# A change to a kernel

A Trainium2 kernel in Tile for eight cores. Each change is traced through the code before it is run; then its result is given, and at the end why.

## The reference

~~~python
import math
import jax, jax.numpy as jnp
from jax import lax
import numpy as np
D_MODEL = 2048
BATCH = 1
SEQ = 256
DEPTH = 1
CHUNK = 64
EPS = 1e-6
MIX_WIDTH = D_MODEL
RET_HEAD_DIM = 128
RET_WIDTH = MIX_WIDTH // 2
RET_HEADS = RET_WIDTH // RET_HEAD_DIM
ROPE_BASE = 10000.0
SWA_HEAD_DIM = 64
SWA_WIDTH = MIX_WIDTH - RET_WIDTH
SWA_HEADS = SWA_WIDTH // SWA_HEAD_DIM
SWA_GQA_RATIO = 8
SWA_KV_HEADS = SWA_HEADS // SWA_GQA_RATIO
SWA_WINDOW = 128
WINDOW_CHUNKS = SWA_WINDOW // CHUNK
RET_COLS = 4 * RET_WIDTH
SWA_Q_COLS = SWA_HEADS * SWA_HEAD_DIM
SWA_KV_COLS = SWA_KV_HEADS * SWA_HEAD_DIM
SWA_COLS = SWA_Q_COLS + 2 * SWA_KV_COLS
IN_COLS = RET_COLS + SWA_COLS
D_FF = ((8 * D_MODEL // 3 + 255) // 256) * 256
CONV_WIDTH = 3
NEG_INF = -1e30
kernel_name = "hybrid_retention_swa_sink_convglu"
def rms_norm(x, g):
    xf = x.astype(jnp.float32)
    y = xf * lax.rsqrt(jnp.mean(xf * xf, axis=-1, keepdims=True) + EPS)
    return (y * g.astype(jnp.float32)).astype(x.dtype)
def rotary(x, pos):
    d = x.shape[-1]
    half = d // 2
    inv_freq = ROPE_BASE ** (-jnp.arange(half, dtype=jnp.float32) / half)
    ang = pos[:, None] * inv_freq[None, :]
    cos = jnp.cos(ang)[None, :, None, :]
    sin = jnp.sin(ang)[None, :, None, :]
    xf = x.astype(jnp.float32)
    x1, x2 = xf[..., :half], xf[..., half:]
    return jnp.concatenate([x1 * cos - x2 * sin, x1 * sin + x2 * cos], axis=-1).astype(x.dtype)
def retention(q, k, v, g, gn_gain):
    B, T, H, d = q.shape
    NC = T // CHUNK
    log_gamma = jnp.log1p(-jnp.exp2(-5.0 - jnp.arange(H, dtype=jnp.float32)))
    idx = jnp.arange(CHUNK, dtype=jnp.float32)
    decay_intra = jnp.exp(log_gamma[:, None, None] * jnp.abs(idx[:, None] - idx[None, :]))
    decay_q = jnp.exp((idx[:, None] + 1.0) * log_gamma[None, :])
    decay_k = jnp.exp((CHUNK - 1.0 - idx)[:, None] * log_gamma[None, :])
    decay_chunk = jnp.exp(CHUNK * log_gamma)
    qc = q.reshape(B, NC, CHUNK, H, d)
    kc = k.reshape(B, NC, CHUNK, H, d)
    vc = v.reshape(B, NC, CHUNK, H, d)
    s = jnp.einsum('bnqhd,bnkhd->bnhqk', qc, kc) * decay_intra[None, None]
    o_intra = jnp.einsum('bnhqk,bnkhe->bnqhe', s, vc)
    def step(S, inp):
        qi, ki, vi = inp
        o = jnp.einsum('bqhd,bhde->bqhe', qi, S) * decay_q[None, :, :, None]
        S = S * decay_chunk[None, :, None, None] + jnp.einsum(
            'bkhd,bkhe->bhde', ki * decay_k[None, :, :, None], vi)
        return S, o
    S0 = jnp.zeros((B, H, d, d), jnp.float32)
    xs = (jnp.moveaxis(qc, 1, 0), jnp.moveaxis(kc, 1, 0), jnp.moveaxis(vc, 1, 0))
    _, o_inter = lax.scan(step, S0, xs)
    o = (o_intra + jnp.moveaxis(o_inter, 0, 1)).astype(jnp.float32).reshape(B, T, H, d)
    mu = jnp.mean(o, axis=-1, keepdims=True)
    var = jnp.mean(jnp.square(o - mu), axis=-1, keepdims=True)
    on = ((o - mu) * lax.rsqrt(var + EPS)).reshape(B, T, H * d) * gn_gain.astype(jnp.float32)
    return (jax.nn.silu(g.astype(jnp.float32)) * on).astype(q.dtype)
def swa_sink_attention(q, k, v, sinks):
    B, T, Hq, d = q.shape
    Hkv = k.shape[2]
    G = Hq // Hkv
    NC = T // CHUNK
    W = WINDOW_CHUNKS
    qc = q.reshape(B, NC, CHUNK, Hkv, G, d)
    kc = k.reshape(B, NC, CHUNK, Hkv, d)
    vc = v.reshape(B, NC, CHUNK, Hkv, d)
    pad = ((0, 0), (W - 1, 0), (0, 0), (0, 0), (0, 0))
    kp = jnp.pad(kc, pad)
    vp = jnp.pad(vc, pad)
    kb = jnp.concatenate([kp[:, j:j + NC] for j in range(W)], axis=2)
    vb = jnp.concatenate([vp[:, j:j + NC] for j in range(W)], axis=2)
    key_chunk = jnp.arange(NC)[:, None] - (W - 1) + (jnp.arange(W * CHUNK) // CHUNK)[None, :]
    valid = key_chunk >= 0
    s = jnp.einsum('bnqhgd,bnkhd->bhgnqk', qc, kb).astype(jnp.float32) * (d ** -0.5)
    s = jnp.where(valid[None, None, None, :, None, :], s, NEG_INF)
    sink = sinks.astype(jnp.float32).reshape(Hkv, G)[None, :, :, None, None, None]
    m = jnp.maximum(jnp.max(s, axis=-1, keepdims=True), sink)
    p = jnp.exp(s - m)
    denom = jnp.sum(p, axis=-1, keepdims=True) + jnp.exp(sink - m)
    pn = (p / denom).astype(v.dtype)
    o = jnp.einsum('bhgnqk,bnkhd->bnqhgd', pn, vb)
    return o.reshape(B, T, Hq * d)
def causal_depthwise_conv(a, w, b):
    F = a.shape[-1]
    y = lax.conv_general_dilated(
        a, w.reshape(CONV_WIDTH, 1, F).astype(a.dtype),
        window_strides=(1,), padding=[(CONV_WIDTH - 1, 0)],
        dimension_numbers=('NWC', 'WIO', 'NWC'), feature_group_count=F)
    return y + b
def setup_float32(seed: int = 0) -> dict:
    key = jax.random.key(0)
    ks = jax.random.split(key, 13)
    f32 = jnp.float32
    nrm = lambda k, shape: jax.random.normal(k, shape, f32)
    return {
        "x": nrm(ks[0], (BATCH, SEQ, D_MODEL)),
        "ln1": 1.0 + 0.02 * nrm(ks[1], (DEPTH, D_MODEL)),
        "w_in": nrm(ks[2], (DEPTH, D_MODEL, IN_COLS)) * D_MODEL ** -0.5,
        "b_swa": 0.02 * nrm(ks[3], (DEPTH, SWA_COLS)),
        "ret_gn": 1.0 + 0.02 * nrm(ks[4], (DEPTH, RET_WIDTH)),
        "sinks": nrm(ks[5], (DEPTH, SWA_HEADS)),
        "w_out": nrm(ks[6], (DEPTH, MIX_WIDTH, D_MODEL)) * MIX_WIDTH ** -0.5,
        "ln2": 1.0 + 0.02 * nrm(ks[7], (DEPTH, D_MODEL)),
        "w_ffn_in": nrm(ks[8], (DEPTH, D_MODEL, 2 * D_FF)) * D_MODEL ** -0.5,
        "conv_w": nrm(ks[9], (DEPTH, CONV_WIDTH, D_FF)) * CONV_WIDTH ** -0.5,
        "conv_b": 0.02 * nrm(ks[10], (DEPTH, D_FF)),
        "w_ffn_out": nrm(ks[11], (DEPTH, D_FF, D_MODEL)) * D_FF ** -0.5,
        "ln_f": 1.0 + 0.02 * nrm(ks[12], (D_MODEL,)),
    }
def reference_float32(x, ln1, w_in, b_swa, ret_gn, sinks, w_out, ln2, w_ffn_in, conv_w, conv_b, w_ffn_out, ln_f):
    B, T, _ = x.shape
    pos = jnp.arange(T, dtype=jnp.float32)
    for l in range(DEPTH):
        h = rms_norm(x, ln1[l])
        p = h @ w_in[l]
        rq, rk, rv, rg = jnp.split(p[..., :RET_COLS], 4, axis=-1)
        sp = p[..., RET_COLS:] + b_swa[l]
        sq = sp[..., :SWA_Q_COLS]
        sk = sp[..., SWA_Q_COLS:SWA_Q_COLS + SWA_KV_COLS]
        sv = sp[..., SWA_Q_COLS + SWA_KV_COLS:]
        rq = rotary(rq.reshape(B, T, RET_HEADS, RET_HEAD_DIM), pos) * (RET_HEAD_DIM ** -0.5)
        rk = rotary(rk.reshape(B, T, RET_HEADS, RET_HEAD_DIM), pos)
        rv = rv.reshape(B, T, RET_HEADS, RET_HEAD_DIM)
        r_out = retention(rq, rk, rv, rg, ret_gn[l])
        s_out = swa_sink_attention(
            sq.reshape(B, T, SWA_HEADS, SWA_HEAD_DIM),
            sk.reshape(B, T, SWA_KV_HEADS, SWA_HEAD_DIM),
            sv.reshape(B, T, SWA_KV_HEADS, SWA_HEAD_DIM),
            sinks[l])
        mix = jnp.concatenate([r_out, s_out.astype(r_out.dtype)], axis=-1)
        x = x + mix @ w_out[l]
        h = rms_norm(x, ln2[l])
        u = h @ w_ffn_in[l]
        a, b = jnp.split(u, 2, axis=-1)
        a = causal_depthwise_conv(a, conv_w[l], conv_b[l])
        x = x + (jax.nn.gelu(a, approximate=False) * b) @ w_ffn_out[l]
    return rms_norm(x, ln_f)
_drawn_inputs = setup_float32
def setup_float32(seed=0):
    import zlib
    import numpy as np
    out = dict(_drawn_inputs(seed))
    spreads = {}
    factors = {'ln1': 2.961,
     'b_swa': 12.85,
     'ret_gn': 6.66,
     'sinks': 64.0,
     'ln2': 10.507,
     'conv_b': 14.99,
     'ln_f': 8.467}
    for name, (base, spread) in spreads.items():
        noise = np.random.default_rng([zlib.crc32(name.encode()), seed]).standard_normal(out[name].shape)
        drawn = base * np.exp(spread * noise) if base else spread * noise
        out[name] = __import__('jax').numpy.asarray(drawn.astype(out[name].dtype))
    for name, factor in factors.items():
        out[name] = (out[name] * factor).astype(out[name].dtype)
    return out
def setup_inputs():
    return {k: jnp.asarray(v).astype(jnp.bfloat16) for k, v in setup_float32(0).items()}
def reference(**inputs):
    out = reference_float32(**{k: v.astype(jnp.float32) for k, v in inputs.items()})
    return jax.tree.map(lambda v: v.astype(jnp.bfloat16), out)
~~~

## The kernel

This version passes the check below. Parts that the changes do not touch are left out, as marked.

~~~python
import contextlib
import ml_dtypes
import numpy as np
import concourse.bass as bass
from concourse import mybir
from concourse.kernels.custom_comms.operand import DstId, remote_transfer
from concourse.libnrt import PhysicalAddress, get_dma_mask_from_physical, logical_to_physical_core_id
ACT = mybir.ActivationFunctionType
ALU = mybir.AluOpType
AXX = mybir.AxisListType.X
BF = mybir.dt.bfloat16
F32 = mybir.dt.float32
R8 = ("core_a", "core_b", "hbm")
C8 = ("hbm", "core_a", "core_b")
EPS = 1e-6
D = 2048
KT = 16
KI = 8
FS = 704
NB = 6
GROUPS = ((0, 128), (128, 64), (192, 64))
def col_block(r):
    return (r % 2) * 4 + r // 2
# ... lines 24 to 37 left out
def _tables():
# ... lines 39 to 56 left out
    NEG = -1e30
# ... lines 58 to 63 left out
def kernel(tc, ins, outs):
# ... lines 65 to 69 left out
    dim_d = nc.inline_tensor(bf(np.concatenate([dec_np, np.tile(im_np, (8, 1))], axis=1)), name="dim_tab")
    x = ins["x"]
    w_in = ins["w_in"]
    POOL = mybir.EngineType.Pool
    SYNC = mybir.DependencyInfo(mybir.DependencyClass.Sync, mybir.DependencyReason.DATA)
    with contextlib.ExitStack() as es:
# ... lines 76 to 78 left out
        cp = es.enter_context(tc.sbuf_pool(name="consts", bufs=1))
        sp = es.enter_context(tc.sbuf_pool(name="acts", bufs=1))
        tp = es.enter_context(tc.sbuf_pool(name="tmp", bufs=2))
        pp = es.enter_context(tc.psum_pool(name="ps", bufs=1))
        def bank(i, shape, dt, name):
            return pp.tile(shape, dt, tag=f"bank{i}", name=name)
        xn = [sp.tile([128, 1024], BF, name=f"xn{h}") for h in range(2)]
        idb_t = cp.tile([128, 128], BF, name="idb")
        idb = idb_t[:]
        vec = cp.tile([8, 128], BF, name="vec")
# ... lines 89 to 92 left out
        pid_sp = nc.sync.partition_id()
        win = wp.tile([128, KI, 6, 256], BF, tag="big", name="win")
        pair = pid_sp // 2
        wsrc = w_in[0, :, 0:5120].rearrange("(k p) (g m c) -> k p g m c", p=128, m=4, c=256)
        for k in range(KI):
            if k % 2 == 0:
                (nc.sync if k else nc.scalar).dma_start(out=win[:, k : k + 2, 5, :], in_=w_in[0, 128 * k : 128 * k + 256, 5120:5376].rearrange("(k p) c -> p k c", p=128))
            nc.sync.dma_start(out=win[:, k, 0:5, :], in_=wsrc[k, :, :, bass.ds(pair, 1), :].rearrange("p g m c -> p (g m) c"))
        queue = []
        def later(dst, src):
            queue.append((dst, src))
        gate = []
        def issue(n):
            for dst, src in queue[:n]:
                d = nc.sync.dma_start(out=dst, in_=src)
                for g in gate:
                    tc.add_manual_dep(d.ins, g.ins.name, SYNC, reason="load after an exchange")
                gate.clear()
            del queue[:n]
        tf = cp.tile([128, 384], F32, name="tf")
        later(tf[:], tf_d[:, :])
        cs = tf[:, 0:256].rearrange("p (h a c) -> p h a c", h=2, a=2)
        idf = tf[:, 256:384]
        dim_t = cp.tile([128, 1028], BF, name="dim")
        dec, im = dim_t[:, 0:256], dim_t[:, 256:1028]
        later(dim_t[:], dim_d[bass.ds(pid_sp * 128, 128), :])
        masks = [im[:, 128:386].rearrange("p (a b) -> p a b", a=2), im[:, 386:772].rearrange("p (a b) -> p a b", a=2)]
        wo = wp.tile([128, KT, 256], BF, name="wo")
        wout = [(wo[:, k0 : k0 + 4, :], ins["w_out"][0, 128 * k0 : 128 * k0 + 512, :].rearrange("(k p) c -> p k c", p=128)) for k0 in range(0, 16, 4)]
        later(*wout[0])
        bsw = cp.tile([128, 256], BF, name="bsw")
        kvh = pid_sp // 4
        later(bsw[:, 0:128], ins["b_swa"][0, bass.ds(pid_sp * 128, 128)].partition_broadcast(128))
        kvb = ins["b_swa"][0, 1024:1280].rearrange("(a c) -> a c", a=2)
        later(bsw[:, 128:256].rearrange("p (a c) -> p a c", a=2), kvb[:, bass.ds(kvh * 64, 64)].partition_broadcast(128))
        snk = cp.tile([128, 2], BF, name="snk")
        later(snk[:], ins["sinks"][0, :].partition_broadcast(128))
        n_tables = len(queue)
        for w in wout[1:]:
            later(*w)
        cvw = cp.tile([4, FS], BF, name="cvw")
        l2r = cp.tile([2, 128], BF, name="l2r")
        gnr = cp.tile([1, 128], BF, name="gnr")
        lnf = cp.tile([128, 256], BF, name="lnf")
        small = [
            (gnr[:], ins["ret_gn"][0:1, :]),
            (cvw[0:3, :], ins["conv_w"][0, :, :]),
            (cvw[3:4, :], ins["conv_b"][0:1, :]),
            (l2r[:], ins["ln2"][0, :].rearrange("(k p) -> k p", p=128)),
            None,
            None,
            (lnf[:], ins["ln_f"][:].partition_broadcast(128)),
        ]
        wf = wp.tile([128, KT, 2, FS], BF, name="wf")
        for c0, c1, n in ((0, 384, 2), (384, 704, 4)):
            for k0 in range(0, 16, n):
                for ab in range(2):
                    src = ins["w_ffn_in"][0, 128 * k0 : 128 * (k0 + n), bass.ds(pid_sp * FS + (5632 * ab + c0), c1 - c0)]
                    later(wf[:, k0 : k0 + n, ab, c0:c1], src.rearrange("(k p) c -> p k c", p=128))
        first = queue[n_tables + 3 :]
        del queue[n_tables + 3 :]
        queue.extend(d or first.pop(0) for d in small)
        queue.extend(first)
        wz = cp.tile([128, 512], BF, name="wz")
        nc.vector.memset(wz[:], 0.0)
        def warm(ps, n):
            for _ in range(n):
                nc.tensor.matmul(ps, lhsT=wz[:, 0:128], rhs=wz[:, 0 : ps.shape[1]], start=True, stop=True)
        warm(bank(5, [128, 512], F32, "warm0")[:], 4)
        vt0 = cp.tile([128, 8], F32, name="vt0")
        def rsqrt_into(out, ms):
            return nc.gpsimd.tensor_tensor(out=out, in0=ms, in1=nhalf[:, 0 : ms.shape[1]], op=ALU.pow)
        ssqr = sp.tile([128, 2], F32, name="ssqr")
        prec = [sp.tile([128, 768], BF, name=f"prec{h}") for h in range(2)]
        mixall = [sp.tile([128, 8, 2, 128], BF, name=f"mixall{h}") for h in range(2)]
        hall = [sp.tile([128, 8, 2, 128], BF, name=f"hall{h}") for h in range(2)]
        sqall = [sp.tile([128, 8], F32, name=f"sqall{h}") for h in range(2)]
        gall = [[sp.tile([128, 8, 2, 128], BF, name=f"gall{h}{i}") for i in range(3)] for h in range(2)]
        fin = [sp.tile([128, 8, 256], BF, name=f"fin{h}") for h in range(2)]
        finq = [sp.tile([128, 24], F32, name=f"finq{h}") for h in range(2)]
        shared = [ssqr, *prec, *mixall, *hall, *sqall, *gall[0], *gall[1], *fin, *finq]
        cc = es.enter_context(tc.collective(replica_groups=[list(range(8))], shared_outs=[t[:] for t in shared], sems=17))
        def core_of(arm, rank):
            node = arm.logical - arm.logical % 8
            pa = PhysicalAddress.from_phys(logical_to_physical_core_id(node + rank, 0, trn_type="TRN2"))
            return pa, get_dma_mask_from_physical(arm.pa.phys, pa.phys)
        def to_partner(*sends):
            for arm in tc.SwitchCoreId([POOL], n=128):
                pa, mask = core_of(arm, arm.logical % 8 ^ 1)
                nq = bin(mask).count("1")
                for dst, src, sem in sends:
                    cc.remote_dma_fused(
                        [remote_transfer(dst_ids=[DstId(rid=pa.rid, pnc=pa.pnc)], dma_engine_mask=mask, remote_sem=cc.sems[sem].sem, src=src, dst=dst)]
                    )
            for dst, src, sem in sends:
                cc.wait_inc(cc.sems[sem], nq, acquire=[dst])
        def allgather(dst, src, sem):
            n = cc.remote_dma_broadcast_einops(dst, src, remote_sem=cc.sems[sem], repeat="R p f -> S p R f")
            cc.wait_inc(cc.sems[sem], n, acquire=[dst])
        ssq = sp.tile([128, 2], F32, name="ssq")
        xT = []
        for h in range(2):
            junk = tp.tile([128, 1024], BF, tag="junk", bufs=1, name=f"junk{h}")
            nc.scalar.activation(junk[:], xn[h][:], ACT.Square, accum_out=ssq[:, h : h + 1])
            t = sp.tile([128, KI, 128], BF, name=f"xT{h}")
            for q in range(0, KI, 4):
                ps = bank((7, 6, 5, 7)[2 * h + q // 4], [128, 4, 128], BF, f"xtp{h}{q}")
                for k in range(q, q + 4):
                    nc.tensor.transpose(ps[:, k - q, :], xn[h][:, 128 * k : 128 * k + 128], idb)
                if h == 0 and q == 0:
                    vps = bank(2, [128, 8], BF, "vps")
                    nc.tensor.transpose(vps[:], vec[:], idb[0:8, 0:8])
                    nc.vector.tensor_copy(vt0[:], vps[:])
                nc.vector.tensor_tensor(out=t[:, q : q + 4], in0=ps[:], in1=vt0[:, q : q + 4].unsqueeze(2).to_broadcast([128, 4, 128]), op=ALU.mult)
            xT.append(t)
        to_partner((ssqr[:], ssq[:], 12))
        for h in range(2):
            nc.vector.memset(fin[h][:], 0.0)
            nc.vector.memset(finq[h][:], 0.0)
        ones_b = cp.tile([128, 1], BF, name="ones_b")
        nc.vector.memset(ones_b[:], 1.0)
        ones_f = cp.tile([128, 128], F32, name="ones_f")
        nc.vector.memset(ones_f[:], 1.0)
        nhalf = cp.tile([128, 2], F32, name="nhalf")
        nc.vector.memset(nhalf[:], -0.5)
        ss1 = sp.tile([128, 2], F32, name="ss1")
        nc.vector.tensor_tensor(out=ss1[:], in0=ssq[:], in1=ssqr[:], op=ALU.add)
        ms1 = sp.tile([128, 2], F32, name="ms1")
        nc.vector.tensor_scalar(out=ms1[:], in0=ss1[:], scalar1=1.0 / D, scalar2=EPS, op0=ALU.mult, op1=ALU.add)
        rsq1 = sp.tile([128, 2], F32, name="rsq1")
        rsqrt_into(rsq1[:], ms1[:])
        rsq1h = sp.tile([128, 2], F32, name="rsq1h")
        nc.vector.tensor_scalar(out=rsq1h[:], in0=rsq1[:], scalar1=0.5, scalar2=None, op0=ALU.mult)
        rs1 = [rsq1[:, h : h + 1] for h in range(2)]
        rs1h = [rsq1h[:, h : h + 1] for h in range(2)]
        csr = []
        issue(n_tables)
        def rope_table(h):
            c = sp.tile([128, 2, 64], F32, name=f"csr{h}")
            nc.vector.tensor_scalar(out=c[:], in0=cs[:, h], scalar1=rs1[h], scalar2=None, op0=ALU.mult)
            csr.append(c)
        own = (pid_e % 2) * 128
        oth = 128 - own
        kvc = (pid_e // 4) * 64
        P1, P2, PO = [], [], []
        for h in range(2):
            PO.append(bank(3 * h, [128, 4, 128], F32, f"PO_{h}"))
            P2.append(bank(3 * h + 1, [128, 512], F32, f"P2_{h}"))
            P1.append(bank(3 * h + 2, [128, 4, 128], F32, f"P1_{h}"))
        def project(h, k):
            st, sk = k == 0, dict(skip_group_check=True)
            lt = xT[h][:, k, :]
            last = k == KI - 1
            nc.tensor.matmul(PO[h][:], lhsT=lt, rhs=win[:, k, 0:4, bass.ds(oth, 128)], start=st, stop=last)
            nc.tensor.matmul(P2[h][:, 256:384], lhsT=lt, rhs=win[:, k, 4, bass.ds(oth, 128)], start=st, stop=last, **sk)
            kv = win[:, k, 5, :].rearrange("p (a c) -> p a c", a=2)
            nc.tensor.matmul(P2[h][:, 128:256], lhsT=lt, rhs=kv[:, :, bass.ds(kvc, 64)], start=False, stop=False, **sk)
            nc.tensor.matmul(P2[h][:, 0:128], lhsT=lt, rhs=win[:, k, 4, bass.ds(own, 128)], start=False, stop=False, **sk)
        def project_own(h, k):
            nc.tensor.matmul(P1[h][:], lhsT=xT[h][:, k, :], rhs=win[:, k, 0:4, bass.ds(own, 128)], start=k == 0, stop=False, skip_group_check=True)
        psend = []
        def send(h):
            t = sp.tile([128, 768], BF, name=f"psend{h}")
            gate.append(nc.scalar.copy(t[:, 0:512], PO[h][:].rearrange("p g c -> p (g c)")))
            nc.vector.tensor_copy(t[:, 512:768], P2[h][:, 128:384])
            psend.append(t)
            if h:
                to_partner(*((prec[i][:], psend[i][:], 13 + i) for i in range(2)))
        def accumulate_swa(h):
            sk = dict(skip_group_check=True)
            nc.tensor.matmul(P2[h][:, 0:128], lhsT=idb, rhs=prec[h][:, 640:768], start=False, stop=False, **sk)
            nc.tensor.matmul(P2[h][:, 128:256], lhsT=idb, rhs=prec[h][:, 512:640], start=False, stop=True, **sk)
        def accumulate_ret(h):
            nc.tensor.matmul(P1[h][:].rearrange("p g c -> p (g c)"), lhsT=idb, rhs=prec[h][:, 0:512], start=False, stop=True, skip_group_check=True)
        vN, kT_r, kT_s, sw = [], [], [], []
        mixT = [sp.tile([128, 2, 128], BF, name=f"mixT{h}") for h in range(2)]
        p_sb = [sp.tile([128, 2, 130 + 128 * h], BF, name=f"p_sb{h}") for h in range(2)]
        nc.vector.memset(p_sb[1][:], 0.0)
        qzs = [sp.tile([128, 2, 128], BF, name=f"qz{h}") for h in range(2)]
# ... lines 272 to 274 left out
        def retention(h):
            P = P1[h][:].rearrange("p g c -> p (g c)")
            qk = P[:, 0:256].rearrange("p (a b c) -> p (a b) c", a=2, b=2)
            A = tp.tile([128, 2, 2, 64], F32, tag="rA", name=f"rA{h}")
            B = tp.tile([128, 2, 2, 64], F32, tag="rB", name=f"rB{h}")
            f4 = lambda t: t[:].rearrange("p a b c -> p (a b) c")
            nc.vector.tensor_tensor(out=f4(A), in0=qk, in1=csr[h][:, 0, :].unsqueeze(1).to_broadcast([128, 4, 64]), op=ALU.mult)
            yield "1"
            nc.vector.tensor_tensor(out=f4(B), in0=qk, in1=csr[h][:, 1, :].unsqueeze(1).to_broadcast([128, 4, 64]), op=ALU.mult)
            yield "1b"
            rot = tp.tile([128, 2, 2, 64], BF, tag="rot", name=f"rot{h}")
# ... lines 286 to 288 left out
            v = sp.tile([128, 128], BF, name=f"vN{h}")
            nc.scalar.activation(v[:], P[:, 256:384], ACT.Copy, scale=rs1[h])
            vN.append(v)
            th = tp.tile([128, 128], F32, tag="th", name=f"th{h}")
            tg = tp.tile([128, 128], F32, tag="tg", name=f"tg{h}")
# ... lines 294 to 299 left out
            qkT = sp.tile([128, 2, 128], BF, name=f"qkT{h}")
# ... lines 301 to 303 left out
            sg = tp.tile([128, 128], F32, tag="sg", name=f"sg{h}")
# ... lines 305 to 310 left out
            pt = tp.tile([128, 2, 128], BF, tag="rpt", name=f"rpt{h}")
# ... lines 312 to 318 left out
            st = tp.tile([128, 6], F32, tag="bnst", name=f"bnst{h}")
            nc.vector.bn_stats(st[:], ops[:])
            yield "8"
            mv = tp.tile([128, 2], F32, tag="bnmv", name=f"bnmv{h}")
            nc.vector.bn_aggr(mv[:], st[:])
            ve = tp.tile([128, 1], F32, tag="bnve", name=f"bnve{h}")
            nc.gpsimd.tensor_scalar(out=ve[:], in0=mv[:, 1:2], scalar1=EPS, scalar2=None, op0=ALU.add)
            rg = tp.tile([128, 1], F32, tag="bnrg", name=f"bnrg{h}")
            rsqrt_into(rg[:], ve[:])
            yield "8b"
            oc = tp.tile([128, 128], F32, tag="oc", name=f"oc{h}")
            nc.vector.scalar_tensor_tensor(out=oc[:], in0=ops[:], scalar=mv[:, 0:1], in1=sg[:], op0=ALU.subtract, op1=ALU.mult)
            yield "9"
            ro = tp.tile([128, 128], BF, tag="ro", name=f"rout{h}")
            nc.scalar.activation(ro[:], oc[:], ACT.Copy, scale=rg[:])
            yield "10"
            tp2 = bank((7, 2)[h], [128, 128], BF, f"rot2{h}")
            nc.tensor.transpose(tp2[:], ro[:], idb)
            gate.append(nc.scalar.activation(mixT[h][:, 0, :], tp2[:], ACT.Copy, scale=vt[:, 26:27]))
            yield "11"
        def swa(h):
            P = P2[h]
            s = sp.tile([128, 5, 64], BF, name=f"sw{h}")
            sv = s[:].rearrange("p a b -> p (a b)")
            nc.vector.scalar_tensor_tensor(out=sv[:, 192:320], in0=P[:, 128:256], scalar=rs1[h], in1=bsw[:, 128:256], op0=ALU.mult, op1=ALU.add)
            nc.vector.scalar_tensor_tensor(out=sv[:, 0:128], in0=P[:, 0:128], scalar=rs1[h], in1=bsw[:, 0:128], op0=ALU.mult, op1=ALU.add)
            nc.vector.tensor_copy(sv[:, 128:192], sv[:, 192:256])
            sw.append(s)
            yield "1"
            tps = bank((0, 3)[h], [128, 2, 128], BF, f"stp{h}")
            nc.tensor.transpose(tps[:, 0, :], sv[:, 0:128], idb)
            tk = bank((7, 0)[h], [128, 128], BF, f"stk{h}")
            nc.tensor.transpose(tk[:], sv[:, 128:256], idb)
            yield "2"
            kk = sp.tile([128, 128], BF, name=f"skT{h}")
# ... lines 354 to 359 left out
            nk = 128 + 64 * h
            sps = bank((1, 4)[h], [128, 2, 256], F32, f"ss{h}")
            for hd in range(2):
                nc.tensor.matmul(sps[:, hd, 0 : nk + 1], lhsT=im[:, 0:128], rhs=masks[h][:, hd, :], start=True, stop=False, skip_group_check=True)
                if h:
                    nc.tensor.matmul(sps[:, hd, 0:64], lhsT=qz[:, hd, :], rhs=kT_s[0][:, 64:128], start=False, stop=False, skip_group_check=True)
                nc.tensor.matmul(sps[:, hd, nk - 128 : nk], lhsT=qz[:, hd, :], rhs=kk[:], start=False, stop=True, skip_group_check=True)
            yield "4"
            m0 = tp.tile([128, 2], F32, tag="m0", name=f"m0{h}")
            nc.vector.reduce_max(m0[:], sps[:, :, 0 : nk + 1], axis=AXX)
            nm = tp.tile([128, 2], F32, tag="nm", name=f"nm{h}")
            nc.vector.tensor_scalar(out=nm[:], in0=m0[:], scalar1=-0.125, scalar2=None, op0=ALU.mult)
            yield "5"
            den = tp.tile([128, 2], F32, tag="den", name=f"den{h}")
# ... lines 374 to 379 left out
            pT = tp.tile([128, 2, nb, 128], BF, tag="pT", name=f"pT{h}")
# ... lines 381 to 384 left out
            rd = tp.tile([128, 2], F32, tag="rd", name=f"rd{h}")
# ... lines 386 to 393 left out
            so = tp.tile([128, 2, 64], BF, tag="so", name=f"sout{h}")
# ... lines 395 to 400 left out
        def mix_exchange(h):
            if h:
                nc.scalar.activation(gel[:], wz[:, 0:1], ACT.Gelu)
            allgather(mixall[h][:].rearrange("p r a b -> p r (a b)"), mixT[h][:].rearrange("p a b -> p (a b)"), h)
        gel = cp.tile([128, 1], F32, name="gel")
        xcol = (pid_e // 2) * 256
        x1l = [sp.tile([128, 2, 128], BF, name=f"x1l{h}") for h in range(2)]
        x1b = [sp.tile([128, 2, 128], BF, name=f"x1b{h}") for h in range(2)]
        x1n = [sp.tile([128, 256], BF, name=f"x1n{h}") for h in range(2)]
        op = []
        def out_proj_part(h, q):
            ps = op[h]
            cb = q // 4
            if q % 4 == 0:
                nc.tensor.matmul(ps[:, cb, :], lhsT=xn[h][:, bass.ds(xcol + 128 * cb, 128)], rhs=idb, start=True, stop=False)
            for r in range(2 * (q % 4), 2 * (q % 4) + 2):
                for j in range(2):
                    nc.tensor.matmul(ps[:, cb, :], lhsT=wo[:, 8 * j + r, 128 * cb : 128 * cb + 128], rhs=mixall[h][:, r, j, :], start=False, stop=(r == 7 and j == 1))
        def out_proj(h):
# ... lines 420 to 428 left out
            sq = tp.tile([128, 2, 128], BF, tag="x1sq", name=f"x1sq{h}")
# ... lines 430 to 432 left out
        def x1_stats(h, sq):
            qs = bank((6, 0)[h], [128, 1], F32, f"qs{h}")
            for cb in range(2):
                nc.tensor.matmul(qs[:], lhsT=sq[:, cb, :], rhs=ones_b[:], start=cb == 0, stop=cb == 1)
            qf = tp.tile([128, 1], F32, tag="qf", name=f"qf{h}")
            gate.append(nc.vector.tensor_copy(qf[:], qs[:]))
            n = cc.remote_dma_broadcast_einops(sqall[h][:].unsqueeze(2), qf[:], remote_sem=cc.sems[4 + h], repeat="R p f -> S p R f")
            cc.wait_inc(cc.sems[4 + h], n, acquire=[sqall[h][:]])
        def x1_natural(h):
            xt = bank((6, 0)[h], [128, 2, 128], BF, f"x1t{h}")
            for cb in range(2):
                nc.tensor.transpose(xt[:, cb, :], x1b[h][:, cb, :], idb)
            nc.vector.tensor_copy(x1n[h][:], xt[:].rearrange("p a b -> p (a b)"))
        vt = cp.tile([128, 27], F32, name="vt")
        nc.vector.memset(vt[:], 0.0)
        def channel_columns():
            vp2 = bank(7, [128, 27], BF, "vp2")
            nc.tensor.transpose(vp2[:, 26:27], gnr[:], idb[0:1, 0:1])
            nc.tensor.transpose(vp2[:, 0:2], l2r[:], idb[0:2, 0:2])
            for b in range(NB):
                w = 128 if b < 5 else 64
                nc.tensor.transpose(vp2[0:w, 2 + 4 * b : 6 + 4 * b], cvw[:, 128 * b : 128 * b + w], idb[0:4, 0:4])
            nc.scalar.copy(vt[:, 0:22], vp2[:, 0:22])
            nc.scalar.copy(vt[0:64, 22:26], vp2[0:64, 22:26])
            nc.scalar.copy(vt[:, 26:27], vp2[:, 26:27])
        chains = dict(r=retention(0), s=swa(0), R=retention(1), S=swa(1))
        order = (
            "a0 p0 b0 a1 b1 p1 a2 b2 p2 a3 b3 p3 a4 b4 a5 b5 a6 b6 a7 send0 b7 send1 p4 p5 p6 p7 q0 q1 +s ++ s1 r1 r1b r1c q2 q3 s2 q4 *s s3 r2 q5 s4 S1 q6 r3 q7 ** "
            "s5 r5 r6 S2 w4x5 s6 R1 r7 r8 S3 s7 r8b R1b v S4 s8 g r9 s9 w2x3 s10 R1c R2 r10 w2x4 s11 r11 0 R3 S5 w2x4 R5 R6 G S6 w6x6 R7 R8 R8b S7 w6x4 S8 R9 S9 A S10 R10 R11 S11 1 "
            "B C D E F I H o"
        )
        for step in order.split():
            k = int(step[-1]) if step[-1].isdigit() else -1
            if step[0] == "w":
                i, n = map(int, step[1:].split("x"))
                warm(bank(i, [128, 128], F32, f"warm{i}")[:], n)
            elif step == "send0":
                send(0)
            elif step == "send1":
                send(1)
                issue(3 + 5 + 7)
                rope_table(0)
                rope_table(1)
                for h in range(2):
                    nk = 128 + 64 * h
                    nc.vector.tensor_scalar(out=masks[h][0:2, :, nk], in0=snk[0:2, :], scalar1=8.0, scalar2=None, op0=ALU.mult)
            elif step[0] in "ab":
                project("ab".index(step[0]), k)
            elif step[0] in "pq":
                project_own("pq".index(step[0]), k)
            elif step[0] in "+*":
                (accumulate_swa if step[1] == "s" else accumulate_ret)("+*".index(step[0]))
            elif step in "01":
                mix_exchange(int(step))
                issue(4 - 4 * int(step))
                if step == "0":
                    op.append(bank(7, [128, 2, 128], F32, "op0"))
            elif step in "gG":
                gates["gG".index(step)]()
            elif step == "v":
                channel_columns()
            elif step == "o":
                sq0 = out_proj(0)
                issue(5)
            elif step in "ABCDEFIH":
                out_proj_part(0, "ABCDEFIH".index(step))
            else:
                assert next(chains[step[0]]) == step[1:], step
        wu = wp.tile([128, 8, 5, 256], BF, tag="big", name="wu")
        wuh = wp.tile([128, 4, 256], BF, name="wuh")
        for b in range(5):
            src = ins["w_ffn_out"][0, :, :].rearrange("(r f) c -> f r c", f=FS)
            later(wu[:, :, b, :], src[128 * b : 128 * b + 128])
        for q in range(2):
            src = ins["w_ffn_out"][0, :, :].rearrange("(m q f) c -> q f m c", q=2, f=FS)
            later(wuh[64 * q : 64 * q + 64], src[q, 640:704])
        sq1 = out_proj(1)
        wl = wp.tile([128, KT, 2, 64], BF, name="wl")
        rs2b, dgs = [], []
        def norm2(h):
            ss = tp.tile([128, 1], F32, tag="ss2", name=f"ss2{h}")
            nc.vector.reduce_sum(ss[:], sqall[h][:], axis=AXX)
            ms = tp.tile([128, 1], F32, tag="ms2", name=f"ms2{h}")
            nc.vector.tensor_scalar(out=ms[:], in0=ss[:], scalar1=1.0 / D, scalar2=EPS, op0=ALU.mult, op1=ALU.add)
            r = tp.tile([128, 1], F32, tag="r2", name=f"r2{h}")
            rsqrt_into(r[:], ms[:])
            dg = tp.tile([128, 128], F32, tag="dg", name=f"dg{h}")
            nc.vector.tensor_scalar(out=dg[:], in0=idf, scalar1=r[:], scalar2=None, op0=ALU.mult)
            dgs.append(dg)
        def norm2_rows(h):
            ps = bank((6, 0)[h], [128, 128], F32, f"rsb{h}")
            nc.tensor.matmul(ps[:], lhsT=ones_f[:], rhs=dgs[h][:], start=True, stop=True)
            b = sp.tile([128, 128], F32, name=f"rs2b{h}")
            nc.vector.tensor_copy(b[:], ps[:])
            rs2b.append(b)
        gT = [sp.tile([128, NB, 128], BF, name=f"gT{h}") for h in range(2)]
        aS = [sp.tile([128, NB, 130], BF, name=f"aS{h}") for h in range(2)]
# ... lines 530 to 562 left out
        def ffn_gate(h, b, ps, pa, pbb):
            w = 128 if b < 5 else 64
            a = aS[h]
            bs = tp.tile([128, 128], BF, tag="bs", bufs=4, name=f"bs{h}{b}")
            y = tp.tile([128, 128], F32, tag="cy", bufs=3, name=f"cy{h}{b}")
            y1 = tp.tile([128, 128], F32, tag="cy1", bufs=3, name=f"cy1{h}{b}")
            y2 = tp.tile([128, 128], F32, tag="cy2", bufs=3, name=f"cy2{h}{b}")
            ge = tp.tile([128, 128], BF, tag="ge", bufs=4, name=f"ge{h}{b}")
# ... lines 571 to 576 left out
            def taps():
                nc.vector.scalar_tensor_tensor(out=y1[0:w, :], in0=a[0:w, b, 1:129], scalar=cw(1), in1=y[0:w, :], op0=ALU.mult, op1=ALU.add)
                nc.vector.scalar_tensor_tensor(out=y2[0:w, :], in0=a[0:w, b, 2:130], scalar=cw(2), in1=y1[0:w, :], op0=ALU.mult, op1=ALU.add)
                nc.scalar.activation(ge[0:w, :], y2[0:w, :], ACT.Gelu)
            def product():
                nc.vector.tensor_tensor(out=gT[h][0:w, b, :], in0=ge[0:w, :], in1=bs[0:w, :], op=ALU.mult)
                if b % 2:
                    i = b // 2
                    allgather(gall[h][i][:].rearrange("p r a b -> p r (a b)"), gT[h][:, b - 1 : b + 1, :].rearrange("p a b -> p (a b)"), [6, 7, 8][i] + 3 * h)
# ... lines 586 to 588 left out
        def advance():
            for stages in pending[::-1]:
                stages.pop(0)()
            pending[:] = [p for p in pending if p]
        gh = [sp.tile([128, 4, 128], BF, name=f"gh{h}") for h in range(2)]
        def ffn_out(h):
            g5 = gall[h][2][0:64, :, 1, :].rearrange("p (m q) t -> p m q t", q=2)
            nc.vector.tensor_copy(gh[h][0:64], g5[:, :, 0, :])
            nc.vector.tensor_copy(gh[h][64:128], g5[:, :, 1, :])
            ps = [bank(((7, 6, 2), (1, 0, 3))[h][c], [128, w], F32, f"y{h}{c}") for c, (_, w) in enumerate(GROUPS)]
            cs_ = [slice(c0, c0 + w) for c0, w in GROUPS]
            for c in range(3):
                nc.tensor.matmul(ps[c][:], lhsT=idb, rhs=x1n[h][:, cs_[c]], start=True, stop=False)
            for b in range(4):
                for r in range(8):
                    for c in range(3):
                        nc.tensor.matmul(ps[c][:], lhsT=gall[h][b // 2][:, r, b % 2, :], rhs=wu[:, r, b, cs_[c]], start=False, stop=False)
            for c in range(3):
                for r in range(8):
                    nc.tensor.matmul(ps[c][:], lhsT=gall[h][2][:, r, 0, :], rhs=wu[:, r, 4, cs_[c]], start=False, stop=False)
                for m in range(4):
                    nc.tensor.matmul(ps[c][:], lhsT=gh[h][:, m, :], rhs=wuh[:, m, cs_[c]], start=False, stop=m == 3)
            return ps
        def fin_incs():
            total = 0
            for r in range(8):
                src_pa, dst_pa = (PhysicalAddress.from_phys(logical_to_physical_core_id(q, 0, trn_type="TRN2")) for q in (r, 0))
                total += bin(get_dma_mask_from_physical(src_pa.phys, dst_pa.phys)).count("1")
            return 2 * total
        def ffn_send(h, ps):
            z = sp.tile([128, 256], BF, name=f"z{h}")
            zs = sp.tile([128, 3], F32, name=f"zs{h}")
            jk = tp.tile([128, 256], BF, tag="jk", name=f"jk{h}")
            for c, (c0, w) in enumerate(GROUPS):
                cols = slice(c0, c0 + w)
                last = nc.vector.tensor_tensor(out=z[:, cols], in0=ps[c][:], in1=lnf[:, cols], op=ALU.mult)
                nc.scalar.activation(jk[:, cols], ps[c][:], ACT.Square, accum_out=zs[:, c : c + 1])
            for arm in tc.SwitchCoreId([POOL], n=128):
                me = arm.logical % 8
                pa, mask = core_of(arm, 0)
                sem = cc.sems[15 + h].sem
                for src, dst in ((z[:], fin[h][:, col_block(me), :]), (zs[:], finq[h][:, 3 * me : 3 * me + 3])):
                    cc.remote_dma_fused([remote_transfer(dst_ids=[DstId(rid=pa.rid, pnc=pa.pnc)], dma_engine_mask=mask, remote_sem=sem, src=src, dst=dst)])
                if not me:
                    cc.wait_inc(cc.sems[15 + h], fin_incs(), acquire=[fin[h][:], finq[h][:]])
            return last
        def final(h):
            zj = tp.tile([128, 24], F32, tag="zj", name=f"zj{h}")
            zm = tp.tile([128, 1], F32, tag="zm", name=f"zm{h}")
            nc.vector.tensor_tensor_reduce(out=zj[:], in0=finq[h][:], in1=ones_f[:, 0:24], scale=1.0 / D, scalar=EPS, op0=ALU.mult, op1=ALU.add, accum_out=zm[:])
            zr = tp.tile([128, 1], F32, tag="zr", name=f"zr{h}")
            rsqrt_into(zr[:], zm[:])
            yo = sp.tile([128, D], BF, name=f"yo{h}")
            f = fin[h][:].rearrange("p r c -> p (r c)")
            nc.scalar.activation(yo[:, 1536:2048], f[:, 1536:2048], ACT.Copy, scale=zr[:])
            nc.vector.tensor_scalar(out=yo[:, 0:512], in0=f[:, 0:512], scalar1=zr[:], scalar2=None, op0=ALU.mult)
            nc.vector.tensor_scalar(out=yo[:, 512:1536], in0=f[:, 512:1536], scalar1=zr[:], scalar2=None, op0=ALU.mult)
            return yo
        def store(h, yo):
            rows = outs[0][0, 128 * h : 128 * h + 128, :]
            a = [eng.dma_start(out=rows[:, c0:c1], in_=yo[:, c0:c1]) for eng, c0, c1 in ((nc.sync, 0, 512), (nc.scalar, 1536, 2048), (nc.sync, 512, 1536))]
            return a
        done = ffn_in_first(3)
        norm2(0)
# ... lines 653 to 676 left out
        for d in d0:
            tc.add_manual_dep(d.ins, last.ins.name, SYNC, reason="after the last exchange is ready")
        store(1, final(1))
~~~

## The check

Each version is built for the chip and then run in the instruction-level simulator with its race detector on. The run must end, and the outputs must be finite and agree with the reference within bounds. A version can fail by a data race, a semaphore race, a deadlock, NaN or inf, wrong values, a read of memory that it has not written, or a refusal by the build. The simulator fills memory that was never written with NaN and refuses most reads of bytes that still belong to an earlier tile. Tile gives a tile its slot at its first write; tiles of one tag take their slots in the order in which the code first writes them, while other ready work may be reordered; a deadlock over slots is found when the kernel is built.

## Change 1, to the kernel above

~~~diff
--- before.py
+++ after.py
@@ -120,11 +120,11 @@
         wo = wp.tile([128, KT, 256], BF, name="wo")
         wout = [(wo[:, k0 : k0 + 4, :], ins["w_out"][0, 128 * k0 : 128 * k0 + 512, :].rearrange("(k p) c -> p k c", p=128)) for k0 in range(0, 16, 4)]
         later(*wout[0])
-        bsw = cp.tile([128, 256], BF, name="bsw")
+        bsw = cp.tile([2, 256], BF, name="bsw")
         kvh = pid_sp // 4
-        later(bsw[:, 0:128], ins["b_swa"][0, bass.ds(pid_sp * 128, 128)].partition_broadcast(128))
+        later(bsw[:, 0:128], ins["b_swa"][0, bass.ds(pid_sp * 128, 128)].partition_broadcast(2))
         kvb = ins["b_swa"][0, 1024:1280].rearrange("(a c) -> a c", a=2)
-        later(bsw[:, 128:256].rearrange("p (a c) -> p a c", a=2), kvb[:, bass.ds(kvh * 64, 64)].partition_broadcast(128))
+        later(bsw[:, 128:256].rearrange("p (a c) -> p a c", a=2), kvb[:, bass.ds(kvh * 64, 64)].partition_broadcast(2))
         snk = cp.tile([128, 2], BF, name="snk")
         later(snk[:], ins["sinks"][0, :].partition_broadcast(128))
         n_tables = len(queue)
@@ -168,9 +168,8 @@
         hall = [sp.tile([128, 8, 2, 128], BF, name=f"hall{h}") for h in range(2)]
         sqall = [sp.tile([128, 8], F32, name=f"sqall{h}") for h in range(2)]
         gall = [[sp.tile([128, 8, 2, 128], BF, name=f"gall{h}{i}") for i in range(3)] for h in range(2)]
-        fin = [sp.tile([128, 8, 256], BF, name=f"fin{h}") for h in range(2)]
-        finq = [sp.tile([128, 24], F32, name=f"finq{h}") for h in range(2)]
-        shared = [ssqr, *prec, *mixall, *hall, *sqall, *gall[0], *gall[1], *fin, *finq]
+        fin = [sp.tile([128, 8, 264], BF, name=f"fin{h}") for h in range(2)]
+        shared = [ssqr, *prec, *mixall, *hall, *sqall, *gall[0], *gall[1], *fin]
         cc = es.enter_context(tc.collective(replica_groups=[list(range(8))], shared_outs=[t[:] for t in shared], sems=17))
         def core_of(arm, rank):
             node = arm.logical - arm.logical % 8
@@ -192,8 +191,7 @@
         ssq = sp.tile([128, 2], F32, name="ssq")
         xT = []
         for h in range(2):
-            junk = tp.tile([128, 1024], BF, tag="junk", bufs=1, name=f"junk{h}")
-            nc.scalar.activation(junk[:], xn[h][:], ACT.Square, accum_out=ssq[:, h : h + 1])
+            nc.scalar.activation(fin[h][:, 0:4, 0:256], xn[h][:].rearrange("p (a b) -> p a b", a=4), ACT.Square, accum_out=ssq[:, h : h + 1])
             t = sp.tile([128, KI, 128], BF, name=f"xT{h}")
             for q in range(0, KI, 4):
                 ps = bank((7, 6, 5, 7)[2 * h + q // 4], [128, 4, 128], BF, f"xtp{h}{q}")
@@ -208,7 +206,6 @@
         to_partner((ssqr[:], ssq[:], 12))
         for h in range(2):
             nc.vector.memset(fin[h][:], 0.0)
-            nc.vector.memset(finq[h][:], 0.0)
         ones_b = cp.tile([128, 1], BF, name="ones_b")
         nc.vector.memset(ones_b[:], 1.0)
         ones_f = cp.tile([128, 128], F32, name="ones_f")
@@ -225,6 +222,18 @@
         nc.vector.tensor_scalar(out=rsq1h[:], in0=rsq1[:], scalar1=0.5, scalar2=None, op0=ALU.mult)
         rs1 = [rsq1[:, h : h + 1] for h in range(2)]
         rs1h = [rsq1h[:, h : h + 1] for h in range(2)]
+        rinv = sp.tile([128, 2], F32, name="rinv")
+        nc.vector.tensor_tensor(out=rinv[:], in0=ms1[:], in1=rsq1[:], op=ALU.mult)
+        rhl = sp.tile([128, 2, 2], BF, name="rhl")
+        nc.vector.tensor_copy(rhl[:, :, 0], rinv[:])
+        nc.vector.tensor_tensor(out=rhl[:, :, 1], in0=rinv[:], in1=rhl[:, :, 0], op=ALU.subtract)
+        rrow = [sp.tile([2, 128], BF, name=f"rrow{h}") for h in range(2)]
+        def scale_rows():
+            ps = bank(6, [2, 2, 128], BF, "rrow")
+            for h in range(2):
+                nc.tensor.transpose(ps[:, h, :], rhl[:, h, :], idb)
+            for h in range(2):
+                nc.vector.tensor_copy(rrow[h][:], ps[:, h, :])
         csr = []
         issue(n_tables)
         def rope_table(h):
@@ -260,6 +269,7 @@
                 to_partner(*((prec[i][:], psend[i][:], 13 + i) for i in range(2)))
         def accumulate_swa(h):
             sk = dict(skip_group_check=True)
+            nc.tensor.matmul(P2[h][:, 0:256], lhsT=rrow[h][:], rhs=bsw[:], start=False, stop=False, **sk)
             nc.tensor.matmul(P2[h][:, 0:128], lhsT=idb, rhs=prec[h][:, 640:768], start=False, stop=False, **sk)
             nc.tensor.matmul(P2[h][:, 128:256], lhsT=idb, rhs=prec[h][:, 512:640], start=False, stop=True, **sk)
         def accumulate_ret(h):
@@ -340,9 +350,9 @@
             P = P2[h]
             s = sp.tile([128, 5, 64], BF, name=f"sw{h}")
             sv = s[:].rearrange("p a b -> p (a b)")
-            nc.vector.scalar_tensor_tensor(out=sv[:, 192:320], in0=P[:, 128:256], scalar=rs1[h], in1=bsw[:, 128:256], op0=ALU.mult, op1=ALU.add)
-            nc.vector.scalar_tensor_tensor(out=sv[:, 0:128], in0=P[:, 0:128], scalar=rs1[h], in1=bsw[:, 0:128], op0=ALU.mult, op1=ALU.add)
-            nc.vector.tensor_copy(sv[:, 128:192], sv[:, 192:256])
+            nc.scalar.activation(s[:, 2:4, :], P[:, 128:192].unsqueeze(1).to_broadcast([128, 2, 64]), ACT.Copy, scale=rs1[h])
+            nc.scalar.activation(sv[:, 0:128], P[:, 0:128], ACT.Copy, scale=rs1[h])
+            nc.scalar.activation(s[:, 4, :], P[:, 192:256], ACT.Copy, scale=rs1[h])
             sw.append(s)
             yield "1"
             tps = bank((0, 3)[h], [128, 2, 128], BF, f"stp{h}")
@@ -457,8 +467,8 @@
             nc.scalar.copy(vt[:, 26:27], vp2[:, 26:27])
         chains = dict(r=retention(0), s=swa(0), R=retention(1), S=swa(1))
         order = (
-            "a0 p0 b0 a1 b1 p1 a2 b2 p2 a3 b3 p3 a4 b4 a5 b5 a6 b6 a7 send0 b7 send1 p4 p5 p6 p7 q0 q1 +s ++ s1 r1 r1b r1c q2 q3 s2 q4 *s s3 r2 q5 s4 S1 q6 r3 q7 ** "
-            "s5 r5 r6 S2 w4x5 s6 R1 r7 r8 S3 s7 r8b R1b v S4 s8 g r9 s9 w2x3 s10 R1c R2 r10 w2x4 s11 r11 0 R3 S5 w2x4 R5 R6 G S6 w6x6 R7 R8 R8b S7 w6x4 S8 R9 S9 A S10 R10 R11 S11 1 "
+            "a0 p0 b0 a1 b1 p1 a2 b2 p2 a3 b3 p3 a4 b4 a5 b5 p4 a6 b6 t a7 send0 b7 send1 p5 p6 p7 q0 q1 +s ++ s1 r1 r1b r1c q2 q3 s2 s3 q4 *s r2 q5 s4 S1 r3 q6 q7 ** "
+            "s5 r5 r6 S2 w4x5 s6 R1 r7 r8 S3 s7 r8b R1b v S4 s8 g r9 s9 w2x3 s10 R1c R2 r10 w2x4 s11 r11 0 R3 S5 w2x4 R5 R6 G S6 w6x6 R7 R8 R8b S7 w6x4 S8 R9 S9 A S10 R10 S11 R11 1 "
             "B C D E F I H o"
         )
         for step in order.split():
@@ -489,6 +499,8 @@
                     op.append(bank(7, [128, 2, 128], F32, "op0"))
             elif step in "gG":
                 gates["gG".index(step)]()
+            elif step == "t":
+                scale_rows()
             elif step == "v":
                 channel_columns()
             elif step == "o":
@@ -614,10 +626,11 @@
             for r in range(8):
                 src_pa, dst_pa = (PhysicalAddress.from_phys(logical_to_physical_core_id(q, 0, trn_type="TRN2")) for q in (r, 0))
                 total += bin(get_dma_mask_from_physical(src_pa.phys, dst_pa.phys)).count("1")
-            return 2 * total
+            return total
         def ffn_send(h, ps):
-            z = sp.tile([128, 256], BF, name=f"z{h}")
-            zs = sp.tile([128, 3], F32, name=f"zs{h}")
+            z = sp.tile([128, 264], BF, name=f"z{h}")
+            zs = z[:, 256:264].bitcast(F32)
+            nc.vector.memset(z[:, 256:264], 0.0)
             jk = tp.tile([128, 256], BF, tag="jk", name=f"jk{h}")
             for c, (c0, w) in enumerate(GROUPS):
                 cols = slice(c0, c0 + w)
@@ -627,22 +640,27 @@
                 me = arm.logical % 8
                 pa, mask = core_of(arm, 0)
                 sem = cc.sems[15 + h].sem
-                for src, dst in ((z[:], fin[h][:, col_block(me), :]), (zs[:], finq[h][:, 3 * me : 3 * me + 3])):
-                    cc.remote_dma_fused([remote_transfer(dst_ids=[DstId(rid=pa.rid, pnc=pa.pnc)], dma_engine_mask=mask, remote_sem=sem, src=src, dst=dst)])
+                dst = fin[h][:, me, :]
+                cc.remote_dma_fused([remote_transfer(dst_ids=[DstId(rid=pa.rid, pnc=pa.pnc)], dma_engine_mask=mask, remote_sem=sem, src=z[:], dst=dst)])
                 if not me:
-                    cc.wait_inc(cc.sems[15 + h], fin_incs(), acquire=[fin[h][:], finq[h][:]])
+                    cc.wait_inc(cc.sems[15 + h], fin_incs(), acquire=[fin[h][:]])
             return last
         def final(h):
-            zj = tp.tile([128, 24], F32, tag="zj", name=f"zj{h}")
+            zj = tp.tile([128, 32], F32, tag="zj", name=f"zj{h}")
             zm = tp.tile([128, 1], F32, tag="zm", name=f"zm{h}")
-            nc.vector.tensor_tensor_reduce(out=zj[:], in0=finq[h][:], in1=ones_f[:, 0:24], scale=1.0 / D, scalar=EPS, op0=ALU.mult, op1=ALU.add, accum_out=zm[:])
+            nc.vector.tensor_tensor_reduce(
+                out=zj[:].rearrange("p (r c) -> p r c", r=8), in0=fin[h][:, :, 256:264].bitcast(F32), in1=ones_f[:, 0:32].rearrange("p (r c) -> p r c", r=8),
+                scale=1.0 / D, scalar=EPS, op0=ALU.mult, op1=ALU.add, accum_out=zm[:],
+            )
             zr = tp.tile([128, 1], F32, tag="zr", name=f"zr{h}")
             rsqrt_into(zr[:], zm[:])
             yo = sp.tile([128, D], BF, name=f"yo{h}")
-            f = fin[h][:].rearrange("p r c -> p (r c)")
-            nc.scalar.activation(yo[:, 1536:2048], f[:, 1536:2048], ACT.Copy, scale=zr[:])
-            nc.vector.tensor_scalar(out=yo[:, 0:512], in0=f[:, 0:512], scalar1=zr[:], scalar2=None, op0=ALU.mult)
-            nc.vector.tensor_scalar(out=yo[:, 512:1536], in0=f[:, 512:1536], scalar1=zr[:], scalar2=None, op0=ALU.mult)
+            by_col = sorted(range(8), key=col_block)
+            out = lambda r: yo[:, 256 * col_block(r) : 256 * col_block(r) + 256]
+            for r in by_col[6:]:
+                nc.scalar.activation(out(r), fin[h][:, r, 0:256], ACT.Copy, scale=zr[:])
+            for r in by_col[:6]:
+                nc.vector.tensor_scalar(out=out(r), in0=fin[h][:, r, 0:256], scalar1=zr[:], scalar2=None, op0=ALU.mult)
             return yo
         def store(h, yo):
             rows = outs[0][0, 128 * h : 128 * h + 128, :]
~~~

### Trace

1. The diff, hunk by hunk.
 - `bsw` goes from 128 partitions to 2; both of its loads broadcast to 2.
 - `finq` goes; `fin[h]` becomes [128, 8, 264]; `shared` loses two tiles.
 - `junk` goes; Square writes into `fin[h][:, 0:4, 0:256]`.
 - The `finq` memset goes.
 - `rinv`, `rhl`, `rrow` and `scale_rows` are new, the last on bank 6.
 - `accumulate_swa` gains a K=2 matmul into `P2[h][:, 0:256]`.
 - `swa` replaces three Vector instructions by three ACTIVATEs.
 - `order` moves p4, s3, q6 and S11, and adds `t` with its dispatch arm.
 - `fin_incs` returns `total`; `z` is 264 wide with `zs` as a float32 view; one send replaces two.
 - `final` reads the strided statistics and scales eight blocks.

2. Bias algebra. Was: P·rs + bias. Now: (P + rinv·bias)·rs, with `rinv` = ms1·ms1^(-0.5) = 1/rs. `rhl[:, :, 0]` is the bfloat16 rounding of `rinv`, and `rhl[:, :, 1]` is the remainder, so the pair carries about 16 bits. `rrow[h]` is [2, 128] with rows hi and lo; `bsw` [2, 256] has the same bias in both rows. The contraction over 2 gives (hi+lo)·bias per token. Columns 0:128 of P2 are own queries and 128:256 are keys and values; `bsw` has the same layout. The values agree.

3. Is the bias sent to the partner too, and so counted twice? `send` copies `P2[h][:, 128:384]`, which includes the kv columns. `send0` and `send1` both stand before `+s` and `*s` in `order`, and the new matmul writes bytes that this copy reads, so Tile records a write-after-read edge. The packet holds the partial without the bias; each core adds it once.

4. Accumulation bits. In `project`, of the matmuls into `P2[h]`, only the k=0 one into `P2[h][:, 256:384]` has start=True; it clears the bank's bits, as the Trainium skill's PSUM page says of `first_mm`. At k=0 columns 128:256 and 0:128 are then overwritten and their bits set; k=1..7 add. The bias matmul has start=False on 0:256, all already set, so it adds. It is 256 fp32 columns, inside one bank. The two `prec` matmuls follow on the same columns.

5. Transposes in `scale_rows`. `ps` is [2, 2, 128] bfloat16; input `rhl[:, h, :]` is [128, 2], identity [128, 128], output [2, 128]. This matches in.T @ identity. Output runs start at bytes 0 and 256 and hold 128 elements, so every pair fills an aligned word, as the PSUM page's transpose rule requires. Output dtype equals input dtype. Vector then reads PSUM at bfloat16 and writes `rrow` at partitions 0 and 1, where `bsw` also starts.

6. Bank 6 at `t`. The visible earlier tenant is `xtp04` (index 2·0+1 of (7, 6, 5, 7)), read by the Vector multiply that makes `xT[0][:, 4:8]`. Projection banks are 0 to 5. So `rrow` takes bank 6 after that read, and its own last reads are the two copies. Later visible users, among them `qs0`, `x1t0` and warms on 6, come after. No cycle here.

7. Could PE at `t` wait on something behind PE? The chain is ssq (ScalarE Square of `xn`), exchange on semaphore 12, ss1, ms1, Pool pow, `rinv`, `rhl`. The partner's ssq also depends only on its Square. No link needs a projection from either core, so the PE wait ends. `bsw` is loaded by `issue(n_tables)` when `gate` is still empty, so its DMA has no edge to a later exchange.

8. The step parser. "t" is not in "ab", "pq", "+*", "01" or "gG"; it reaches `elif step == "t"`. The p sequence is 0,1,2,3,4,5,6,7; q is 0..7 before `**`. The s chain reads s1 s2 s3 s4 s5; r reads r1 r1b r1c r2 r3; the end reads S10 R10 S11 R11. The generator assertions hold. S11 now precedes R11; R11 itself allocates `rot21` on bank 2 and consumes it in the same step, so no PSUM tile of the R chain is held across S11 by that swap. The middle of the chains is left out.

9. New ACTIVATEs in `swa`. Old: s[3], s[4] from P 128:256, and s[2] a copy of s[3]. New: `s[:, 2:4, :]` from P 128:192 repeated by a zero step, s[4] from 192:256, s[0:2] from 0:128. All 320 columns are written. ScalarE may read PSUM, and `scale=rs1[h]` is a float32 [128, 1] as in `v`. `rs1` comes from the Pool pow, long issued.

10. Does Square into `fin` collide with arrivals? Square is followed by `nc.vector.memset(fin[h][:], 0.0)`, which covers all 8·264 columns and is ordered after Square by the shared tile. Arrivals come from `ffn_send`, whose data needs all-gathers that every core feeds through projections using `rsq1`. Core 0's later acquire names the same tile. The output view [128, 4, 256] with row step 264 matches the rearranged `xn`. Other cores read only zeros in `final`: the memset is the writer.

11. Statistics in `z`. `zs` is columns 256:264 as four floats; byte offset 512 is a multiple of 4. Memset fills all four, then three accumulator outputs replace slots 0 to 2; slot 3 stays 0. Both writers touch the same bytes of the tile `z`, so they are ordered, and the send reads all of `z[:]`. Low halves of a float viewed as bfloat16 can look like NaN; is that a fault? The transfer is bfloat16 to bfloat16 with no cast, and every arithmetic reader uses `.bitcast(F32)`. `fin[h][:, r, 0:256]` leaves those columns out. No arithmetic meets the pattern; a check of finiteness on the raw copy itself is not shown.

12. Counting. Each core formerly sent two transfers on `sems[15 + h]`, each popcount(mask) increments, and the wait was 2·total. Now one transfer from each of ranks 0..7, and the wait is total. The two h values use different semaphores. All senders are required, so no subset satisfies the wait.

13. Column order. Rank r lands in `fin[:, r]`; `out(r)` writes at 256·col_block(r). `by_col` is 0,2,4,6,1,3,5,7. Ranks 5 and 7 (blocks 6, 7) fill 1536:2048 on ScalarE; the first six fill 0:1536. First trip r=0 fills 0:256, r=6 fills 768:1024, last r=7 fills 1792:2048. `store` slices are all covered.

14. `final` reduction: in0 [128, 8, 4] with row step 132 floats, in1 `ones_f[:, 0:32]` as [128, 8, 4], written at the start, out `zj` of 32. The sum of 32 entries includes eight zeros, so the mean is unchanged. Space: `junk` frees 2048 bytes, `finq` 192; `fin` grows 256, `rrow` 512 and small tiles follow. Net use falls.

15. Weighing. No fault was found on the printed lines. The riskiest new access is the float statistics carried as bfloat16 inside `z`; `in0=fin[h][:, :, 256:264].bitcast(F32)` closes it, since the bytes return to their own type before use. Second is the bias matmul, closed by the set bits of columns 0:256. The forecast is a pass, with residual doubt over checks on the raw copy and the lines left out.

Verdict before the run: it passes the check (chance of passing: 77 in 100).

### Result

The version produced NaN or inf.

~~~text
concourse.bass_interp.WorkerFailure: Worker process crashed during simulation: 1 (exit code 1), 2 (exit code 1), 4 (exit code 1), 6 (exit code 1), 7 (exit code 1), 8 (exit code 1)
Worker 1 raised bass_rust.NonfiniteError: z0_1956 has 2 nan elements, 0.005918560606060606%
(The other workers' errors are in this exception's `raised`, and on stderr.)
~~~

## Trying a fix

The message is worker 1's; the other workers' errors are not printed. `z0` has 2 NaN elements, and 2 / (128·264) is the printed percentage, so the tile is judged as bfloat16. Change 1 made `zs = z[:, 256:264].bitcast(F32)`, which puts 3·128 = 384 float32 sums there. The low half of each is arbitrary mantissa bits; a half with its eight exponent bits all ones reads as NaN or inf, 1 in 256, about 1.5 expected. Step 11 raised this pattern and then let it pass. The repair must make every bfloat16 of the packet a number, while keeping the precision and the single send. A high part and a remainder, as `rhl` already has, does both. The reader's bitcast in `final` must change too.

~~~diff
--- before.py
+++ after.py
@@ -630,5 +630,5 @@
         def ffn_send(h, ps):
             z = sp.tile([128, 264], BF, name=f"z{h}")
-            zs = z[:, 256:264].bitcast(F32)
+            zs = sp.tile([128, 3], F32, name=f"zs{h}")
             nc.vector.memset(z[:, 256:264], 0.0)
             jk = tp.tile([128, 256], BF, tag="jk", name=f"jk{h}")
@@ -637,4 +637,6 @@
                 last = nc.vector.tensor_tensor(out=z[:, cols], in0=ps[c][:], in1=lnf[:, cols], op=ALU.mult)
                 nc.scalar.activation(jk[:, cols], ps[c][:], ACT.Square, accum_out=zs[:, c : c + 1])
+            nc.vector.tensor_copy(z[:, 256:259], zs[:])
+            nc.vector.tensor_tensor(out=z[:, 259:262], in0=zs[:], in1=z[:, 256:259], op=ALU.subtract)
             for arm in tc.SwitchCoreId([POOL], n=128):
                 me = arm.logical % 8
@@ -647,8 +649,8 @@
             return last
         def final(h):
-            zj = tp.tile([128, 32], F32, tag="zj", name=f"zj{h}")
+            zj = tp.tile([128, 64], F32, tag="zj", name=f"zj{h}")
             zm = tp.tile([128, 1], F32, tag="zm", name=f"zm{h}")
             nc.vector.tensor_tensor_reduce(
-                out=zj[:].rearrange("p (r c) -> p r c", r=8), in0=fin[h][:, :, 256:264].bitcast(F32), in1=ones_f[:, 0:32].rearrange("p (r c) -> p r c", r=8),
+                out=zj[:].rearrange("p (r c) -> p r c", r=8), in0=fin[h][:, :, 256:264], in1=ones_f[:, 0:64].rearrange("p (r c) -> p r c", r=8),
                 scale=1.0 / D, scalar=EPS, op0=ALU.mult, op1=ALU.add, accum_out=zm[:],
             )
~~~

Each sum travels as three high parts and three remainders, all finite bfloat16, with two zeros behind; `final` adds all 64 entries, so the mean keeps about 16 bits. The packet, its count and its semaphore are unchanged. `zj` grows by 128 bytes in each of two slots and `zs` returns, less than `junk` freed. The remaining risks are the reduction with a bfloat16 and a float32 input, and a race that the early stop hid. A pass is likely. Chance of passing: 85 in 100.

The patched version passed the check.

The run confirms that the bfloat16 packet passes once it holds no raw float halves; the patched version was not run on a chip. The patch cures the fault that the check reports and keeps the single send. It gives up the float32 sums and adds two Vector instructions before each send.

"The repair must make every bfloat16" is too strong: by the rule below, a packet declared and sent as float32 would serve too. "Each sum" travels as one high part and one remainder.

## Why change 1 failed

The rule is that, where a read is tested for finite values, the bytes are tested in the dtype of the view through which the instruction or the DMA reads them; the send reads `z[:]` with no bitcast, so as bfloat16. Before the change the sums had their own float32 tiles, `zs` and `finq`, and a transfer of their own.

Only the check objects to these bytes; a chip should carry them unchanged. Source and destination share a dtype, so by the Trainium skill's DMA page no cast occurs, and `final` bitcasts back.

The trace in hindsight. Step 11 raised the right question and then closed it because "every arithmetic reader uses `.bitcast(F32)`". That assumed that the finiteness test covers arithmetic only, although the check as described lists NaN or inf as a failure of its own, beside outputs that must be finite. The step's last clause admits that a check on the raw copy "is not shown", and step 15 keeps that as residual doubt, but neither estimates how likely it is to trip.

Counting would have settled the odds: about 1.5 NaNs per tile, over two tiles on each of eight cores, so a clean run was most unlikely. Step 15 named this access as the riskiest and closed it with the bitcast in `final`, a read that comes after the transfer and cannot protect it.

Steps 12 and 13 and the 32-entry sum of step 14 hold on recounting.

To carry over. When float32 values are packed into a tile declared bfloat16, check the dtype of the view in every read that covers those bytes (the declared dtype where there is no bitcast), plain DMA copies included, and estimate how often a float's lower half forms a bfloat16 NaN.
